# A change to a kernel

A Trainium2 kernel in raw Bass. Each change is traced through the code before it is run; then its result is given, and at the end why.

## The inputs

From the reference program:

~~~python
D_MODEL = 1024
BATCH = 1
SEQ = 512
DEPTH = 1
MLA_HEADS = 8
MLA_NOPE = 64
MLA_ROPE = 32
MLA_V = 64
MLA_QK = MLA_NOPE + MLA_ROPE
MLA_Q_RANK = 384
MLA_KV_RANK = 256
ROPE_THETA = 10000.0
NSA_HEADS = 8
NSA_KV_HEADS = 2
NSA_GROUP = NSA_HEADS // NSA_KV_HEADS
NSA_HEAD_DIM = 64
N_BRANCH = 3
CMP_BLOCK = 32
CMP_STRIDE = 16
CMP_HIDDEN = 128
SEL_BLOCK = 64
SEL_TOP_N = 16
WINDOW = 512
FORCE_SCORE = 1e4
REL_BUCKETS = 32
REL_MAX_DIST = 128
D_FF = 4 * D_MODEL
Q_BLOCK = 128
SEL_Q_BLOCK = 64
EPS = 1e-6
MLA_OUT = MLA_HEADS * MLA_V
NSA_OUT = NSA_HEADS * NSA_HEAD_DIM
MIX_WIDTH = MLA_OUT + NSA_OUT
IN_SPLIT_SIZES = (MLA_Q_RANK, MLA_KV_RANK, MLA_ROPE, NSA_HEADS * NSA_HEAD_DIM,
                  2 * N_BRANCH * NSA_KV_HEADS * NSA_HEAD_DIM, N_BRANCH * NSA_HEADS)
D_IN = sum(IN_SPLIT_SIZES)
kernel_name = "hymba_mla_nsa_hybrid_block"
_drawn_inputs = setup_inputs
def setup_inputs(seed: int = 0) -> dict:
    key = jax.random.key(seed)
    ks = jax.random.split(key, 21)
    L = DEPTH
    def nrm(k, shape, scale):
        return jax.random.normal(k, shape, jnp.float32) * scale
    def gain(k, shape):
        return 1.0 + 0.01 * jax.random.normal(k, shape, jnp.float32)
    return {
        "x": nrm(ks[0], (BATCH, SEQ, D_MODEL), 1.0),
        "ln1_g": gain(ks[1], (L, D_MODEL)),
        "w_in": nrm(ks[2], (L, D_MODEL, D_IN), D_MODEL ** -0.5),
        "mla_cq_norm_g": gain(ks[3], (L, MLA_Q_RANK)),
        "mla_ckv_norm_g": gain(ks[4], (L, MLA_KV_RANK)),
        "mla_w_uq": nrm(ks[5], (L, MLA_Q_RANK, MLA_HEADS * MLA_QK), MLA_Q_RANK ** -0.5),
        "mla_w_ukv": nrm(ks[6], (L, MLA_KV_RANK, MLA_HEADS * (MLA_NOPE + MLA_V)), MLA_KV_RANK ** -0.5),
        "mla_q_gain": gain(ks[7], (L, MLA_QK)),
        "mla_k_gain": gain(ks[8], (L, MLA_QK)),
        "nsa_q_gain": gain(ks[9], (L, NSA_HEAD_DIM)),
        "nsa_k_gain": gain(ks[10], (L, N_BRANCH, NSA_HEAD_DIM)),
        "nsa_cmp_pe": nrm(ks[11], (L, 2, CMP_BLOCK, NSA_HEAD_DIM), 0.1),
        "nsa_cmp_w1": nrm(ks[12], (L, 2, CMP_BLOCK * NSA_HEAD_DIM, CMP_HIDDEN), (CMP_BLOCK * NSA_HEAD_DIM) ** -0.5),
        "nsa_cmp_w2": nrm(ks[13], (L, 2, CMP_HIDDEN, NSA_HEAD_DIM), CMP_HIDDEN ** -0.5),
        "rel_bias": nrm(ks[14], (REL_BUCKETS, NSA_HEADS), 0.5),
        "grp_norm_mla": gain(ks[15], (L, MLA_OUT)),
        "grp_norm_nsa": gain(ks[16], (L, NSA_OUT)),
        "w_o": nrm(ks[17], (L, MIX_WIDTH, D_MODEL), MIX_WIDTH ** -0.5),
        "ln2_g": gain(ks[18], (L, D_MODEL)),
        "w_up": nrm(ks[19], (L, D_MODEL, D_FF), D_MODEL ** -0.5),
        "w_down": nrm(ks[20], (L, D_FF, D_MODEL), D_FF ** -0.5),
    }
def setup_inputs(seed=0):
    import zlib
    import numpy as np
    out = dict(_drawn_inputs(seed))
    spreads = {}
    factors = {'ln1_g': 4.749,
     'mla_cq_norm_g': 8.0,
     'mla_ckv_norm_g': 7.623,
     'mla_q_gain': 8.0,
     'mla_k_gain': 8.0,
     'nsa_q_gain': 8.0,
     'nsa_k_gain': 8.0,
     'grp_norm_mla': 8.0,
     'grp_norm_nsa': 8.0,
     'ln2_g': 7.643}
    for name, (base, spread) in spreads.items():
        noise = np.random.default_rng([zlib.crc32(name.encode()), seed]).standard_normal(out[name].shape)
        drawn = base * np.exp(spread * noise) if base else spread * noise
        out[name] = __import__('jax').numpy.asarray(drawn.astype(out[name].dtype))
    for name, factor in factors.items():
        out[name] = (out[name] * factor).astype(out[name].dtype)
    return out
~~~

## The kernel

This version passes the check below. Parts that the changes do not touch are left out, as marked.

~~~python
from contextlib import ExitStack
import concourse.bass as bass
import numpy as np
from concourse import mybir
F32 = mybir.dt.float32
F32R = mybir.dt.float32r
ALU = mybir.AluOpType
ACT = mybir.ActivationFunctionType
AX = mybir.AxisListType
P = 128
D_MODEL, SEQ, D_FF = 1024, 512, 4096
NT = SEQ // P
KD = D_MODEL // P
HEADS = 8
NOPE, ROPE, QK, VD = 64, 32, 96, 64
Q_RANK, KV_RANK = 384, 256
HD = 64
# ... lines 18 to 20 left out
BUCKETS, MAX_DIST = 32, 128
# ... lines 22 to 25 left out
IN_BLOCKS = {
# ... lines 27 to 32 left out
BLOCK_COLS = {b: sum(n for _, n in cols) for b, cols in IN_BLOCKS.items()}
# ... lines 34 to 49 left out
    for half in range(2):
# ... lines 51 to 56 left out
SPLIT_AT = {n: m for m, n in enumerate(n for n, p in enumerate(PIECES) if p[3])}
SPLITS = list(SPLIT_AT)
NEAR = 640
FAR = SEQ + SEQ - CMP_STRIDE
FAR_LEAST = CMP_STRIDE * (NC - 1) + CMP_BLOCK - 1
VEC = NEAR + FAR
# ... lines 63 to 66 left out
    def mark(self, key=0):
        self.count += self.step
        self.known[self.name, key] = self.count
        return self.sem, self.step
    def at(self, key=0):
        return self.sem, self.known.get((self.name, key), self.step)
# ... lines 73 to 78 left out
QK_ROWS = [(b, t) for b in ("uq", "ukv") for t in range(NT)]
# ... lines 80 to 105 left out
def last_user(piece):
# ... lines 107 to 112 left out
        return (*what, i)
    if what[0] == "down":
# ... lines 115 to 124 stand in the diff
        SPLIT_AT_UNIT.setdefault(N_MLA + 58, []).append(_n)
    elif _g in (("nq", NT - 1), ("nkv", NT - 1)):
        SPLIT_AT_UNIT.setdefault(1 + unit_of(ROWS.index(_g), PIECES[SPLITS[_m]][1]), []).append(_n)
    elif _g in _early:
        SPLIT_AFTER.setdefault(DENSE[DENSE.index(_g) - 1], []).append(_n)
# ... lines 130 to 134 left out
for _name, _n in (("ident", P), ("mask", SEQ), ("rope", NT * 64), ("g_q", QK), ("g_k", QK), ("g_nq", HD), ("g_nk", 3 * HD),
                  ("pe", 2 * CMP_BLOCK // 2), ("w2", 2 * HD), ("rel", HEADS)):
    if _name == "rel":
        CONST_LOADED = _at
    CONST_AT[_name] = (_at, _n)
    _at += _n
CONST_COLS = _at
def build(nc, a, out, known):
    with ExitStack() as ctx:
        base = (nc.sbuf_base + 63) // 64 * 64
        top = [base]
        def place(name, cols, dt=F32, at=None, parts=P):
            off = top[0] if at is None else at
            if at is None:
                top[0] += cols * 4
            assert off + cols * 4 <= nc.sbuf_usable_end, (name, off)
            return nc.alloc_sbuf_tensor_at(name, [parts, cols], dt, offset=off)[:, :]
# ... lines 152 to 159 left out
        act_hi = place("act_hi", KD * SEQ, F32R).rearrange("p (k s) -> p k s", k=KD)
        act_lo = place("act_lo", KD * SEQ, F32R).rearrange("p (k s) -> p k s", k=KD)
        r_mla = top[0]
# ... lines 163 to 182 left out
        square = place("square", 512)
# ... lines 184 to 186 left out
        consts = place("consts", CONST_COLS)
        kr = place("kr", NT * ROPE).rearrange("p (t n) -> p t n", t=NT)
        gates = place("gates", NT * 24).rearrange("p (t n) -> p t n", t=NT)
        stats = place("stats", 384)
# ... lines 191 to 197 stand in the diff
        onehot = place("onehot", VEC, at=r_mk + 2560, parts=33)
        bias_vec = place("bias_vec", VEC, at=r_mk + 2560 + VEC * 4, parts=8)
        c_hi = place("c_hi", 5 * SEQ, F32R, at=r_bias).rearrange("p (k s) -> p k s", k=5)
        c_lo = place("c_lo", 5 * SEQ, F32R, at=r_bias + 5 * SEQ * 4).rearrange("p (k s) -> p k s", k=5)
        ln_row = place("ln_row", 2 * D_MODEL, at=r_work).rearrange("p (b n) -> p b n", b=2)
        ln_sq = place("ln_sq", D_MODEL, at=r_work + 8192)
        ln2_row = place("ln2_row", 2 * D_MODEL, at=r_mk).rearrange("p (b n) -> p b n", b=2)
# ... lines 205 to 219 left out
        gain_ln2 = place("gain_ln2", D_MODEL, at=r_nk)
# ... lines 221 to 229 left out
        def const(name, parts=P):
            at, n = CONST_AT[name]
            return consts[0:parts, at:at + n]
# ... lines 233 to 235 left out
        def stat(n):
            stat_at[0] += n
            assert stat_at[0] <= 384
            return stats[:, stat_at[0] - n:stat_at[0]]
        ss_ln, rs_ln = stat(NT), stat(NT)
        ss_c, rs_c, ss_kr = stat(2 * NT), stat(2 * NT), stat(NT)
        ss_row, rs_row = stat(16), stat(16)
        neg_max = stat(8 * 2)
        den, rden = stat(8 * 4), stat(8 * 4)
# ... lines 245 to 250 stand in the diff
        x_in = [signal(f"x_in{t}", 16) for t in range(NT)]
        raw_in = [signal(f"raw_in{s}", 16) for s in range(RAW)]
        ident_in = signal("ident_in", 16)
        consts_in, gain1_in, gainc_in = signal("consts_in", 16), signal("gain1_in", 16), signal("gainc_in", 16)
        onehot_in, vec_out = signal("onehot_in", 16), signal("vec_out", 16)
# ... lines 256 to 259 left out
        dense_done, turned = signal("dense_done"), signal("turned")
        scores, half_scored, mixed = signal("scores"), signal("half_scored"), signal("mixed")
        pair_hi, pair_lo = signal("pair_hi"), signal("pair_lo")
        squares, copied, turn_hi = signal("squares"), signal("copied"), signal("turn_hi")
        probs, relu_done, a_hi_done = signal("probs"), signal("relu_done"), signal("a_hi_done")
        act_pt, exp_small = signal("act_pt"), signal("exp_small")
        summed, scaled, turn_lo = signal("summed"), signal("scaled"), signal("turn_lo")
        lows, dve_pt, o_used = signal("lows"), signal("dve_pt"), signal("o_used")
        mixed_last = signal("mixed_last")
        dve_step, x2_done, sq_done, a_lo_done = signal("dve_step"), signal("x2_done"), signal("sq_done"), signal("a_lo_done")
        y_done = signal("y_done")
        rsqrt_done, pool_step, roped = signal("rsqrt_done"), signal("pool_step"), signal("roped")
        o_summed, mix_done = signal("o_summed"), signal("mix_done")
        vec_dram = nc.dram_tensor("bias_by_distance", [HEADS, VEC], F32, kind="Internal").ap()
        def bank_of(kind, key):
            return known.get(("bank", kind, key), 0)
# ... lines 276 to 280 left out
        def used_by(n):
            what, i, _, _ = PIECES[n]
            last = {"uq": Q_RANK // P, "ukv": KV_RANK // P, "wo": 2}.get(what, 4)
            if what[0] == "up":
                return dense_done.at((*what, i))
            if what[0] == "down":
                return mixed.at((*what, NT - 1)) if i == UP_HALF // 2 - 1 else piece_used.at(n)
            if i % last < last - 1:
                return piece_used.at(n)
# ... lines 290 to 295 stand in the diff
            return tiles[:, :, ::-1]
        block = ctx.enter_context(nc.Block())
        @block.sync
# ... lines 299 to 312 stand in the diff
                    sp.dma_start(out[t * P:(t + 1) * P, c * 512:(c + 1) * 512],
                                 x[:, t, c * 512:(c + 1) * 512]).then_inc(*y_out.mark((t, c)))
            sp.wait_ge(*y_out.at((NT - 1, 1)))
        @block.gpsimd
        def _(pool):
            pool.memset(half_neg, -0.5).then_inc(*pool_step.mark("half"))
# ... lines 319 to 325 stand in the diff
                n = in_.shape[1]
                pool.tensor_tensor(out_, in_, half_neg[0:in_.shape[0], 0:n], ALU.pow).then_inc(*rsqrt_done.mark(key))
            pool.wait_ge(*pool_step.at("half"))
# ... lines 329 to 334 stand in the diff
            pool.wait_ge(*pool_step.at("gq"))
            for name, tab in (("g_q", tab_q), ("g_k", tab_k)):
                g = const(name)
                for n, lo, hi in ((0, 0, NOPE), (NOPE, NOPE, QK), (QK, NOPE + 16, QK), (QK + 16, NOPE, NOPE + 16)):
                    w = hi - lo
                    gain = g[:, lo:hi].unsqueeze(1).to_broadcast([P, NT, w])
                    if n == 0:
                        ins = pool.tensor_scalar(tab[:, :, 0:w], gain, 1.0, 1.0, ALU.mult, ALU.mult)
# ... lines 343 to 350 stand in the diff
                    rsqrt((b, t), rs_c[:, c * NT + t:c * NT + t + 1], ss_c[:, c * NT + t:c * NT + t + 1], width)
            def head_rsqrt(name, t):
# ... lines 353 to 355 left out
                if name == "ukv":
                    pool.tensor_scalar(ss, ss, ss_kr[:, t:t + 1], 1.0, ALU.add, ALU.mult).then_inc(*pool_step.mark(("kr", t)))
                    pool.wait_ge(*pool_step.at(("kr", t)))
                rsqrt((name, t), rs, ss, QK)
            def rotate(name, t):
# ... lines 361 to 365 left out
                if i:
                    pool.wait_ge(*roped.at(QK_ROWS[i - 1]))
                pool.wait_ge(*scaled.at((name, t)))
                for lo, src in ((0, NOPE + 16), (16, NOPE)):
                    sin = tab[:, t, QK + lo:QK + lo + 16].unsqueeze(1).to_broadcast([P, HEADS, 16])
                    ins = pool.tensor_tensor(tmp[:, :, lo:lo + 16], row[:, :, src:src + 16], sin, ALU.mult)
                ins.then_inc(*pool_step.mark(("rot", name, t)))
                pool.wait_ge(*pool_step.at(("rot", name, t)))
                pool.wait_ge(*dve_step.at(("gain", name, t)))
                pool.tensor_tensor(fin[:, :, NOPE:QK], fin[:, :, NOPE:QK], tmp, ALU.add).then_inc(*roped.mark((name, t)))
            head_rsqrt(*QK_ROWS[0])
            for i, key in enumerate(QK_ROWS):
# ... lines 378 to 383 stand in the diff
            for b in ("nq", "nkv"):
# ... lines 385 to 395 left out
            def mix_row_of(g, t):
                pool.wait_ge(*squares.at(("mix", g, t)))
# ... lines 398 to 406 left out
                pool.tensor_scalar(mix_row[:, i % 2, :], src, rs_mix[:, at:at + 1], 1.0, ALU.mult, ALU.mult).then_inc(*pool_step.mark(("scaled", g, t)))
# ... lines 408 to 428 left out
            def ln2_rsqrt(t):
                pool.wait_ge(*squares.at(("ln2", t)))
# ... lines 431 to 435 left out
            ln2_rsqrt(1)
# ... lines 437 to 443 stand in the diff
                act.wait_ge(*raw_in[n % RAW].at(n))
                if m >= RING:
                    act.wait_ge(*used_by(SPLITS[m - RING]))
                act.activation(w_hi[:, m % RING, 0:width], raw[:, n % RAW, 0:width], ACT.Copy).then_inc(*hi_done.mark(n))
            def after(group):
                for n in SPLIT_AFTER.get(group, ()):
                    split_hi(n)
            def to_hi(key, dst, cols, width):
                act.wait_ge(*turned.at(key))
                src = TD[bank_of("T", key)][:, 0:cols * width].rearrange("p (k s) -> p k s", k=cols)
                if key[0] == "mix":
                    src = backwards(src)
                act.activation(dst, src, ACT.Copy).then_inc(*turn_hi.mark(key))
            def ln1_square(t):
                act.wait_ge(*x_in[t].at())
                if t:
                    act.wait_ge(*squares.at(("ln1", t - 1)))
                act.activation(ln_sq, x[:, t, :], ACT.Square, accum_out=ss_ln[:, t:t + 1]).then_inc(*squares.mark(("ln1", t)))
            def ln1_his(t):
# ... lines 463 to 502 stand in the diff
                src = TD[bank_of("T", key)][0:QK, :].rearrange("p (h s) -> p h s", h=4)
                if name == "uq":
                    src = backwards(src)
                dst = m_q[0:QK, t, 4 * half:4 * half + 4, :] if name == "uq" else m_k[0:QK, 4 * half:4 * half + 4, t * P:(t + 1) * P]
                act.activation(dst, src, ACT.Copy).then_inc(*copied.mark(("turned", key)))
            for i, (name, t) in enumerate(QK_ROWS):
# ... lines 509 to 511 left out
                src = [D[bank_of("D", (name, t, c))][:, 0:4 * w].rearrange("p (h n) -> p h n", h=4) for c in range(2)]
                if (name, t) == ("ukv", 1):
                    act.wait_ge(*vec_out.at())
# ... lines 515 to 522 stand in the diff
                        act.wait_ge(*summed.at(QK_ROWS[i - 1]))
                    act.activation(sq[:, 4 * c:4 * c + 4, :], src[c][:, :, 0:n], ACT.Square).then_inc(*squares.mark((name, t, c)))
                for c in range(2):
                    if i >= 2:
                        act.wait_ge(*roped.at(QK_ROWS[i - 2]))
                    if name == "ukv":
                        act.activation(m_v[:, t, 4 * c * VD:(4 * c + 4) * VD].rearrange("p (h n) -> p h n", h=4),
# ... lines 530 to 535 stand in the diff
                kind, t, h = UNITS[n]
                nk = 2 * P if kind == "cmp" else (t + 1) * P
                act.wait_ge(*lows.at(n))
                if n >= 2:
                    act.wait_ge(*turned.at(("p", n - 2)))
                if kind == "cmp":
                    act.activation(p_buf[:, n % 2, 0:nk], s_buf[:, n % 2, 0:nk], ACT.Exp, scale=-1.0).then_inc(*probs.mark(n))
                else:
                    m, d = (h + 8 * out_of(n)) % 16, h + 8 * (out_of(n) % 4)
                    act.activation(p_buf[:, n % 2, 0:nk], s_buf[:, n % 2, 0:nk], ACT.Exp, scale=-1.0,
                                   bias=neg_max[:, m:m + 1], accum_out=den[:, d:d + 1]).then_inc(*probs.mark(n))
            def pt_out(n):
                kind, t, h = UNITS[n]
                nk = 2 * P if kind == "cmp" else (t + 1) * P
                act.wait_ge(*turned.at(("p", n)))
# ... lines 551 to 553 left out
            def row_in(key):
# ... lines 555 to 563 left out
                before = (b, t - 1) if t else ("nq", NT - 1) if b == "nkv" else None
# ... lines 565 to 702 left out
        def _(dve):
            def split_lo(n):
                m, width = SPLIT_AT[n], PIECES[n][2]
                dve.wait_ge(*hi_done.at(n))
                dve.tensor_tensor(w_lo[:, m % RING, 0:width], raw[:, n % RAW, 0:width],
                                  w_hi[:, m % RING, 0:width].bitcast(F32), ALU.subtract).then_inc(*lo_done.mark(n))
            def after(group):
                for n in SPLIT_AFTER.get(group, ()):
                    split_lo(n)
            def to_lo(key, dst, hi, cols):
                dve.wait_ge(*turn_hi.at(key))
                src = TD[bank_of("T", key)][:, 0:cols * P].rearrange("p (k s) -> p k s", k=cols)
# ... lines 715 to 746 stand in the diff
            def latent_row(name, t):
                lo, hi, c = (0, Q_RANK, t) if name == "cq" else (Q_RANK, Q_RANK + KV_RANK, NT + t)
                dve.wait_ge(*rsqrt_done.at((name, t)))
# ... lines 750 to 771 stand in the diff
                                  AX.X, ALU.add).then_inc(*summed.mark((name, t)))
                after((name, t, 1))
            def head_rows(name, t):
                n, tab = (QK, tab_q) if name == "uq" else (NOPE, tab_k)
# ... lines 776 to 778 left out
                dve.wait_ge(*rsqrt_done.at((name, t)))
                dve.wait_ge(*copied.at((name, t, 1)))
                if name == "ukv":
                    dve.wait_ge(*copied.at(("kr", t)))
                    dve.tensor_tensor(row[:, :, NOPE:], kr[:, t, :].unsqueeze(1).to_broadcast([P, HEADS, ROPE]),
                                      rs.unsqueeze(2).to_broadcast([P, HEADS, ROPE]), ALU.mult)
                dve.tensor_tensor(row[:, :, 0:n], row[:, :, 0:n], rs.unsqueeze(2).to_broadcast([P, HEADS, n]),
                                  ALU.mult).then_inc(*scaled.mark((name, t)))
                before = (name, t - 1) if t else ("uq", NT - 1) if name == "ukv" else None
                if before:
                    dve.wait_ge(*turned.at((*before, 1)))
                if t == 0:
                    dve.wait_ge(*pool_step.at("g_q" if name == "uq" else "g_k"))
                dve.wait_ge(*scaled.at((name, t)))
# ... lines 793 to 803 stand in the diff
                bank = S[n % 2]
# ... lines 805 to 830 left out
                dve.tensor_copy(pt_buf[:, n % 2, 0:nk], TD[bank_of("T", ("p", n))][:, 0:nk]).then_inc(*dve_pt.mark(n))
# ... lines 832 to 908 left out
            def pair_los(n):
                if n - 1 in PAIR_KEYS:
# ... lines 911 to 913 left out
                    for g in range(2):
                        ps = slice(64 * g, 64 * g + 64)
                        for half in range(2):
                            ins = dve.tensor_tensor(act_lo[64 * half:64 * half + 64, 4 + g:8:2, cols], n_k[ps, :, cols],
# ... lines 918 to 975 left out
                    dve.tensor_copy(gates, TD[bank_of("T", "gates")][:, 0:NT * 24].rearrange("p (t n) -> p t n", t=NT)).then_inc(*dve_step.mark("gates"))
# ... lines 977 to 982 left out
                    dve.tensor_copy(bias_c[:, :, g, :], TD[bank_of("T", ("bc", g))].rearrange("p (t n) -> p t n", t=NT)).then_inc(*dve_step.mark(("bc", g)))
# ... lines 984 to 1038 left out
                dve.tensor_tensor(xs, D[bank_of("D", ("wo", g, t, c))], xs, ALU.add).then_inc(*x2_done.mark((g, t, c)))
            last = len(UNITS)
            dve.wait_ge(*bias_in.at())
            for n in range(N_MLA, last + 9):
# ... lines 1043 to 1065 left out
                if done >= N_MLA and done < last and UNITS[done][0] == "cmp":
                    mix_lows(1, UNITS[done][1])
# ... lines 1068 to 1087 stand in the diff
                for f in range(UP_HALF):
                    dve.wait_ge(*relu_done.at((half, f)))
                    if f >= 2 or half:
                        dve.wait_ge(*a_lo_done.at((half, f - 2) if f >= 2 else (0, UP_HALF - 2 + f)))
                    dve.tensor_tensor(sq_b[:, f % 2, :], relu_b[:, f % 2, :], relu_b[:, f % 2, :], ALU.mult).then_inc(*sq_done.mark((half, f)))
# ... lines 1093 to 1106 left out
        def _(pe):
            bank_users = {"D": [], "T": []}
            def take(kind, key, freed_by):
                users = bank_users[kind]
                if len(users) >= 2:
                    sig, k = users[-2]
                    pe.wait_ge(*sig.at(k))
                known["bank", kind, key] = len(users) % 2
                users.append((sig_key := freed_by))
                return (D if kind == "D" else T)[(len(users) - 1) % 2]
            def three(dst, act_cols, n, w_cols, start, stop):
                a_h, a_l = act_cols
                w_h, w_l = w_cols
                pe.matmul(dst, a_h, w_h, start=start, stop=False)
                pe.matmul(dst, a_h, w_l, start=False, stop=False)
                return pe.matmul(dst, a_l, w_h, start=False, stop=stop)
            def piece(what, i):
                n = PIECE_AT[what, i]
                pe.wait_ge(*lo_done.at(n))
                m = SPLIT_AT[n] % RING
                return w_hi[:, m, :], w_lo[:, m, :]
            def used(ins, what, i):
                ins.then_inc(*piece_used.mark(PIECE_AT[what, i]))
            def turn(key, tiles, freed_by, kind="T", step=P):
                bank = take(kind, key, freed_by)
                if kind == "D":
                    known["bank", "T", key] = 2 + known["bank", "D", key]
                for i, tile in enumerate(tiles):
                    k, m = tile.shape
# ... lines 1136 to 1144 stand in the diff
                n = BLOCK_COLS[block_]
                key = (block_, t)
# ... lines 1147 to 1154 stand in the diff
                        k = 2 * i + j
                        ins = three(dst, (act_hi[:, k, t * P:(t + 1) * P], act_lo[:, k, t * P:(t + 1) * P]), n,
                                    (h[:, j * n:(j + 1) * n], l[:, j * n:(j + 1) * n]), k == 0, k == KD - 1)
                    if i < 3 and t == NT - 1:
                        used(ins, block_, i)
                if pieces[-1] == 3:
                    ins.then_inc(*dense_done.mark(key))
            def expand(name, t, c):
                k0, kn, w = (0, 3, 4 * QK) if name == "uq" else (3, 2, 4 * (NOPE + VD))
                key = (name, t, c)
                dst = take("D", key, (copied, key))[:, 0:w]
                pe.wait_ge(*turn_lo.at(("cq" if name == "uq" else "ckv", t)))
                for k in range(kn):
                    h, l = piece(name, k)
                    ins = three(dst, (c_hi[:, k0 + k, t * P:(t + 1) * P], c_lo[:, k0 + k, t * P:(t + 1) * P]), w,
                                (h[:, c * w:(c + 1) * w], l[:, c * w:(c + 1) * w]), k == 0, k == kn - 1)
                    if t == NT - 1 and c == 1 and k < kn - 1:
                        used(ins, name, k)
                ins.then_inc(*dense_done.mark(key))
            def turn_heads(name, t):
                pe.wait_ge(*roped.at((name, t)))
# ... lines 1176 to 1207 stand in the diff
                kind, t, h = UNITS[n]
                nk = (t + 1) * P
                bank = S[n % 2]
                if n >= 2:
                    pe.wait_ge(*(dve_step.at(("c0", UNITS[n - 2][1])) if UNITS[n - 2][0] == "cmp" else lows.at(n - 2)))
                if kind == "mla":
                    if h % 4 == 0:
                        pe.wait_ge(*copied.at(("turned", ("ukv", t, h // 4))))
# ... lines 1216 to 1420 left out
def shape_constants():
    p = np.arange(P)
    mask = np.where(SEQ - 1 - p[:, None] - np.arange(SEQ)[None, :] >= 0, 0.0, MASKED).astype(np.float32)
    half = ROPE // 2
# ... lines 1425 to 1429 left out
    onehot = np.zeros((BUCKETS + 1, VEC), np.float32)
    onehot[t5_bucket(dist), np.arange(VEC)] = -1.0
    onehot[:, dist < 0] = 0.0
    onehot[BUCKETS, dist < 0] = 1.0
    return np.eye(P, dtype=np.float32), mask, rope.reshape(P, -1), onehot
def kernel(**inputs):
# ... lines 1436 to 1438 left out
    rows = lambda *gs: np.ascontiguousarray(np.broadcast_to(np.concatenate([g.reshape(-1) for g in gs])[None, :], (P, sum(g.size for g in gs))))
# ... lines 1440 to 1446 left out
        elif what in ("uq", "ukv"):
# ... lines 1448 to 1460 left out
    ident, mask, rope, onehot = shape_constants()
    pe = v["nsa_cmp_pe"][0].reshape(2, CMP_BLOCK // 2, P).transpose(2, 0, 1).reshape(P, -1)
    w2 = v["nsa_cmp_w2"][0].transpose(1, 0, 2).reshape(P, -1)
    consts = np.concatenate([ident, mask, rope, rows(v["mla_q_gain"]), rows(v["mla_k_gain"]), rows(v["nsa_q_gain"]),
                             rows(v["nsa_k_gain"]), pe, w2], axis=1)
# ... lines 1466 to 1472 stand in the diff
    known = {}
    for _ in range(2):
        nc = bacc.Bacc("TRN2", target_bir_lowering=False, num_devices=1)
        ins = {k: nc.dram_tensor(k, x.shape, mybir.dt.from_np(x.dtype), kind="ExternalInput").ap() for k, x in arrays.items()}
# ... lines 1477 to 1480 left out
~~~

## The check

Each version is built for the chip and then run in the instruction-level simulator with its race detector on. The run must end, and the outputs must be finite and agree with the reference within bounds. A version can fail by a data race, a semaphore race, a deadlock, NaN or inf, wrong values, a read of memory that it has not written, or a refusal by the build. The simulator fills memory that was never written with NaN and refuses most reads of bytes that still belong to an earlier tile.

## Change 1, to the kernel above

~~~diff
--- before.py
+++ after.py
@@ -115,10 +115,13 @@
         return (*what, i)
     return (what, NT - 1)
 SPLIT_AFTER, SPLIT_AT_UNIT = {}, {}
-_early = (("cq", NT - 1), ("ckv", NT - 1), ("uq", NT - 1, 1), ("ukv", NT - 1, 1))
+_early = (("uq", NT - 1, 1), ("ukv", NT - 1, 1))
+_named = (("cq", NT - 1), ("ckv", NT - 1))
 for _m, _n in enumerate(SPLITS[RING:]):
     _g = last_user(SPLITS[_m])
     _what = PIECES[_n][0]
+    if _g in _named:
+        continue
     if _what == "wo":
         SPLIT_AT_UNIT.setdefault(N_MLA + WO_SPLIT[PIECES[_n][1]], []).append(_n)
     elif _g == ("wo", 0, NT - 1, 1):
@@ -191,7 +194,7 @@
         tab_q = place("tab_q", NT * 128, at=r_onsa).rearrange("p (t n) -> p t n", t=NT)
         tab_k = place("tab_k", NT * 128, at=r_onsa + 2048).rearrange("p (t n) -> p t n", t=NT)
         o_mla = place("o_mla", NT * 512, at=r_mla).rearrange("p (t n) -> p t n", t=NT)
-        gain_ln1 = place("gain_ln1", D_MODEL, at=r_mla)
+        gain_row = place("gain_row", D_MODEL, at=r_mla, parts=1)
         c_row = place("c_row", NT * (Q_RANK + KV_RANK), at=r_mla + 4096).rearrange("p (t n) -> p t n", t=NT)
         r_mk = r_mla + NT * HEADS * P * 4
         gain_c = place("gain_c", Q_RANK + KV_RANK, at=r_mk)
@@ -245,6 +248,7 @@
         half_neg = stat(8)
         ss_mix, rs_mix = stat(2 * NT), stat(2 * NT)
         pe_col, kc_ss, kc_rs = stat(2), stat(1), stat(1)
+        ones = stat(P)[0:1, :]
         banks = [psum(f"bank{i}") for i in range(8)]
         D, T, S, O = banks[0:2], banks[2:4], banks[4:6], banks[6:8]
         TD = T + D
@@ -290,6 +294,10 @@
             return dense_done.at(last_user(n))
         def up_bank(half, f):
             return ((S + O) if half == 0 else (D + T))[f % 4]
+        def cq_bank(t):
+            return (S + O)[t]
+        def ckv_bank(t):
+            return (D + O)[t]
         def down_banks(half, c):
             return (D + T) if (half + c) % 2 == 0 else (S + O)
         def backwards(tiles):
@@ -299,14 +307,17 @@
         def _(sp):
             def load_x(t):
                 sp.dma_start(x[:, t, :], a["x"][t * P:(t + 1) * P, :]).then_inc(*x_in[t].mark())
-            load_x(0)
-            load_x(1)
+            sp.dma_start(gain_row, a["gain_ln1"]).then_inc(*gain1_in.mark())
             for n, (what, i, width, split) in enumerate(PIECES):
-                if n in (1, 2):
-                    load_x(n + 1)
+                if n < NT:
+                    load_x(n)
                 if n >= RAW:
                     sp.wait_ge(*raw_free(n - RAW))
                 sp.dma_start(raw[:, n % RAW, 0:width], a["weights"][n, :, 0:width]).then_inc(*raw_in[n % RAW].mark(n))
+                if n == 3:
+                    sp.dma_start(gain_c, a["gain_c"]).then_inc(*gainc_in.mark())
+                if n == 4:
+                    sp.dma_start(consts[:, P:CONST_LOADED], a["consts"][:, P:]).then_inc(*consts_in.mark())
             for t in range(NT):
                 for c in range(2):
                     sp.wait_ge(*y_done.at((t, c)))
@@ -319,7 +330,6 @@
             pool.memset(consts[0:33, CONST_AT["rel"][0]:CONST_AT["rel"][0] + 8], MASKED).then_inc(*pool_step.mark("rel0"))
             pool.wait_ge(*pool_step.at("rel0"))
             pool.dma_start(const("rel", 32), a["rel_bias"]).then_inc(*onehot_in.mark("rel"))
-            pool.dma_start(onehot, a["onehot"]).then_inc(*onehot_in.mark("table"))
             def rsqrt(key, out_, in_, width, after=None):
                 pool.tensor_scalar(in_, in_, 1.0 / width, EPS, ALU.mult, ALU.add).then_inc(*pool_step.mark(("ms", key)))
                 pool.wait_ge(*pool_step.at(("ms", key)))
@@ -329,6 +339,7 @@
             for t in range(NT):
                 pool.wait_ge(*squares.at(("ln1", t)))
                 rsqrt(("ln1", t), rs_ln[:, t:t + 1], ss_ln[:, t:t + 1], D_MODEL)
+            pool.dma_start(onehot, a["onehot"]).then_inc(*onehot_in.mark("table"))
             pool.wait_ge(*consts_in.at())
             pool.tensor_scalar(const("g_q"), const("g_q"), -float(QK) ** -0.5, 1.0, ALU.mult, ALU.mult).then_inc(*pool_step.mark("gq"))
             pool.tensor_scalar(const("g_nq"), const("g_nq"), -float(HD) ** -0.5, 1.0, ALU.mult, ALU.mult).then_inc(*pool_step.mark("gnq"))
@@ -343,8 +354,6 @@
                     else:
                         ins = pool.tensor_tensor(tab[:, :, n:n + w], gain, rope[:, :, n - NOPE:n - NOPE + w], ALU.mult)
                 ins.then_inc(*pool_step.mark(name))
-            pool.wait_ge(*dve_step.at("vec3"))
-            pool.dma_start(vec_dram, bias_vec).then_inc(*vec_out.mark())
             for c, (b, width) in enumerate((("cq", Q_RANK), ("ckv", KV_RANK))):
                 for t in range(NT):
                     pool.wait_ge(*squares.at((b, t)))
@@ -378,6 +387,9 @@
                 if i + 1 < len(QK_ROWS):
                     head_rsqrt(*QK_ROWS[i + 1])
                 rotate(*key)
+                if i == 2:
+                    pool.wait_ge(*dve_step.at("vec3"))
+                    pool.dma_start(vec_dram, bias_vec).then_inc(*vec_out.mark())
             pool.wait_ge(*vec_out.at())
             pool.wait_ge(*dense_done.at(("ukv", NT - 1, 1)))
             pool.dma_start(bias, bass.AP(vec_dram.tensor, 0, [[1, P], [VEC, HEADS], [1, SEQ]])).then_inc(*bias_in.mark())
@@ -437,7 +449,6 @@
             ln2_rsqrt(0)
         @block.scalar
         def _(act):
-            act.dma_start(gain_ln1, a["gain_ln1"]).then_inc(*gain1_in.mark())
             act.dma_start(ident, a["consts"][:, 0:P]).then_inc(*ident_in.mark())
             def split_hi(n):
                 m, width = SPLIT_AT[n], PIECES[n][2]
@@ -463,40 +474,49 @@
                 for half in range(2):
                     to_hi(("ln1", t, half), act_hi[:, 4 * half:4 * half + 4, t * P:(t + 1) * P], 4, P)
             ln1_square(0)
-            ln1_square(1)
-            act.dma_start(consts[:, P:CONST_LOADED], a["consts"][:, P:]).then_inc(*consts_in.mark())
-            act.dma_start(gain_c, a["gain_c"]).then_inc(*gainc_in.mark())
             split_hi(SPLITS[0])
-            split_hi(SPLITS[1])
-            ln1_his(0)
-            ln1_square(2)
-            split_hi(SPLITS[2])
-            ln1_his(1)
-            split_hi(SPLITS[3])
-            ln1_square(3)
-            ln1_his(2)
-            ln1_his(3)
+            for t in range(1, NT):
+                ln1_square(t)
+                ln1_his(t - 1)
+                split_hi(SPLITS[t])
+            ln1_his(NT - 1)
             split_hi(SPLITS[4])
-            for t in range(NT):
+            def cq_out(t):
                 key = ("cq", t)
                 act.wait_ge(*dense_done.at(key))
-                bank = D[bank_of("D", key)]
                 if t:
                     act.wait_ge(*squares.at(("cq", t - 1)))
-                act.activation(square[:, 0:Q_RANK], bank[:, 0:Q_RANK], ACT.Square, accum_out=ss_c[:, t:t + 1]).then_inc(*squares.mark(key))
-                act.activation(c_row[:, t, 0:Q_RANK], bank[:, 0:Q_RANK], ACT.Copy).then_inc(*copied.mark(key))
-                after(key)
-            for t in range(NT):
+                act.activation(square[:, 0:Q_RANK], cq_bank(t)[:, 0:Q_RANK], ACT.Square, accum_out=ss_c[:, t:t + 1]).then_inc(*squares.mark(key))
+                act.activation(c_row[:, t, 0:Q_RANK], cq_bank(t)[:, 0:Q_RANK], ACT.Copy).then_inc(*copied.mark(key))
+            def ckv_out(t):
                 key = ("ckv", t)
+                bank = ckv_bank(t)
                 act.wait_ge(*dense_done.at(key))
-                bank = D[bank_of("D", key)]
                 act.wait_ge(*squares.at(("ckv", t - 1) if t else ("cq", NT - 1)))
                 act.activation(square[:, KV_RANK:KV_RANK + ROPE], bank[:, KV_RANK:KV_RANK + ROPE], ACT.Square, accum_out=ss_kr[:, t:t + 1]).then_inc(*squares.mark(("kr", t)))
                 act.activation(square[:, 0:KV_RANK], bank[:, 0:KV_RANK], ACT.Square, accum_out=ss_c[:, NT + t:NT + t + 1]).then_inc(*squares.mark(key))
                 act.activation(kr[:, t, :], bank[:, KV_RANK:KV_RANK + ROPE], ACT.Copy).then_inc(*copied.mark(("kr", t)))
                 act.activation(c_row[:, t, Q_RANK:], bank[:, 0:KV_RANK], ACT.Copy).then_inc(*copied.mark(key))
-                after(key)
-                to_hi(("cq", t), c_hi[:, 0:3, t * P:(t + 1) * P], 3, P)
+            def latent_hi(name, t):
+                lo, n = (0, 3) if name == "cq" else (3, 2)
+                to_hi((name, t), c_hi[:, lo:lo + n, t * P:(t + 1) * P], n, P)
+            cq_out(0)
+            cq_out(1)
+            cq_out(2)
+            for m in (5, 6, 7):
+                split_hi(SPLITS[m])
+            cq_out(3)
+            split_hi(SPLITS[8])
+            latent_hi("cq", 0)
+            latent_hi("cq", 1)
+            split_hi(SPLITS[9])
+            latent_hi("cq", 2)
+            latent_hi("cq", 3)
+            split_hi(SPLITS[10])
+            split_hi(SPLITS[11])
+            for t in range(NT):
+                ckv_out(t)
+            split_hi(SPLITS[12])
             def turned_out(name, t, half):
                 key = (name, t, half)
                 act.wait_ge(*turned.at(key))
@@ -515,8 +535,6 @@
                 if i >= 3:
                     for half in range(2):
                         turned_out(*QK_ROWS[i - 3], half)
-                if name == "uq":
-                    to_hi(("ckv", t), c_hi[:, 3:5, t * P:(t + 1) * P], 2, P)
                 for c in range(2):
                     act.wait_ge(*dense_done.at((name, t, c)))
                     if i:
@@ -530,6 +548,8 @@
                                        src[c][:, :, NOPE:], ACT.Copy).then_inc(*copied.mark(("v", t, c)))
                     act.activation(row[:, 4 * c:4 * c + 4, 0:n], src[c][:, :, 0:n], ACT.Copy).then_inc(*copied.mark((name, t, c)))
                     after((name, t, c))
+                if name == "uq":
+                    latent_hi("ckv", t)
             for half in range(2):
                 turned_out(*QK_ROWS[-3], half)
             def exp_unit(n):
@@ -715,32 +735,32 @@
                 if key[0] == "mix":
                     src = backwards(src)
                 dve.tensor_tensor(dst, src, hi.bitcast(F32), ALU.subtract).then_inc(*turn_lo.mark(key))
-            def ln_rows(t, name, gain):
-                dve.wait_ge(*rsqrt_done.at((name, t)))
-                rows_ = ln_row if name == "ln1" else ln2_row
-                before = t - 2 if name == "ln1" else t + 2
-                if before in range(NT):
-                    dve.wait_ge(*turned.at((name, before, 1)))
-                dve.scalar_tensor_tensor(rows_[:, t % 2, :], x[:, t, :], rs_ln[:, t:t + 1], gain, ALU.mult, ALU.mult).then_inc(*scaled.mark((name, t)))
+            def ln1_rows(t):
+                dve.wait_ge(*rsqrt_done.at(("ln1", t)))
+                for half in range(2):
+                    cols = slice(512 * half, 512 * half + 512)
+                    if t == 0:
+                        dve.wait_ge(*turned.at(("gain", half)))
+                    if t >= 2:
+                        dve.wait_ge(*turned.at(("ln1", t - 2, half)))
+                    dve.scalar_tensor_tensor(ln_row[:, t % 2, cols], x[:, t, cols], rs_ln[:, t:t + 1], D[half],
+                                             ALU.mult, ALU.mult).then_inc(*scaled.mark(("ln1", t, half)))
+            def ln2_rows(t):
+                dve.wait_ge(*rsqrt_done.at(("ln2", t)))
+                if t + 2 < NT:
+                    dve.wait_ge(*turned.at(("ln2", t + 2, 1)))
+                dve.scalar_tensor_tensor(ln2_row[:, t % 2, :], x[:, t, :], rs_ln[:, t:t + 1], gain_ln2, ALU.mult, ALU.mult).then_inc(*scaled.mark(("ln2", t)))
             def ln_lows(t, name):
                 for half in range(2):
                     to_lo((name, t, half), act_lo[:, 4 * half:4 * half + 4, t * P:(t + 1) * P],
                           act_hi[:, 4 * half:4 * half + 4, t * P:(t + 1) * P], 4)
-            dve.wait_ge(*gain1_in.at())
-            ln_rows(0, "ln1", gain_ln1)
-            split_lo(SPLITS[0])
-            ln_rows(1, "ln1", gain_ln1)
-            split_lo(SPLITS[1])
-            ln_lows(0, "ln1")
-            split_lo(SPLITS[2])
-            ln_rows(2, "ln1", gain_ln1)
-            ln_lows(1, "ln1")
-            split_lo(SPLITS[3])
-            ln_rows(3, "ln1", gain_ln1)
-            ln_lows(2, "ln1")
-            ln_lows(3, "ln1")
+            dve.memset(ones, 1.0).then_inc(*dve_step.mark("ones"))
+            for t in range(NT):
+                ln1_rows(t)
+                split_lo(SPLITS[t])
+                ln_lows(t, "ln1")
             split_lo(SPLITS[4])
-            for j in range(4):
+            def vec_out_of(j):
                 lo, hi = 512 * j, min(512 * (j + 1), VEC)
                 dve.wait_ge(*turned.at(("vec", j)))
                 dve.tensor_copy(bias_vec[:, lo:hi], TD[bank_of("T", ("vec", j))][0:8, 0:hi - lo]).then_inc(*dve_step.mark(f"vec{j}"))
@@ -750,22 +770,31 @@
                 dve.wait_ge(*copied.at((name, t)))
                 dve.scalar_tensor_tensor(c_row[:, t, lo:hi], c_row[:, t, lo:hi], rs_c[:, c:c + 1], gain_c[:, lo:hi],
                                          ALU.mult, ALU.mult).then_inc(*scaled.mark((name, t)))
+            def latent_lo(name, t):
+                lo, n = (0, 3) if name == "cq" else (3, 2)
+                at = (slice(None), slice(lo, lo + n), slice(t * P, (t + 1) * P))
+                to_lo((name, t), c_lo[at], c_hi[at], n)
             dve.wait_ge(*gainc_in.at())
+            latent_row("cq", 0)
+            latent_row("cq", 1)
+            for m in (5, 6):
+                split_lo(SPLITS[m])
+            latent_row("cq", 2)
+            split_lo(SPLITS[7])
+            latent_row("cq", 3)
+            split_lo(SPLITS[8])
+            latent_lo("cq", 0)
+            latent_lo("cq", 1)
+            split_lo(SPLITS[9])
+            latent_lo("cq", 2)
+            latent_lo("cq", 3)
+            split_lo(SPLITS[10])
+            split_lo(SPLITS[11])
             for t in range(NT):
-                after(("cq", t))
-                if t:
-                    latent_row("cq", t - 1)
-            latent_row("cq", NT - 1)
-            for t in range(NT):
-                after(("ckv", t))
-                to_lo(("cq", t), c_lo[:, 0:3, t * P:(t + 1) * P], c_hi[:, 0:3, t * P:(t + 1) * P], 3)
-                if t:
-                    latent_row("ckv", t - 1)
-            latent_row("ckv", NT - 1)
+                latent_row("ckv", t)
+            split_lo(SPLITS[12])
             def head_sums(name, t):
                 n = QK if name == "uq" else NOPE
-                if name == "uq":
-                    to_lo(("ckv", t), c_lo[:, 3:5, t * P:(t + 1) * P], c_hi[:, 3:5, t * P:(t + 1) * P], 2)
                 after((name, t, 0))
                 dve.wait_ge(*squares.at((name, t, 1)))
                 dve.tensor_reduce(ss_row[:, 8 * (t % 2):8 * (t % 2) + 8], qk_sq[:, 0:HEADS * n].rearrange("p (h n) -> p h n", h=HEADS),
@@ -793,11 +822,16 @@
                 dve.tensor_tensor(fin, row, tab[:, t, 0:QK].unsqueeze(1).to_broadcast([P, HEADS, QK]),
                                   ALU.mult).then_inc(*dve_step.mark(("gain", name, t)))
             head_sums(*QK_ROWS[0])
+            latent_lo("ckv", 0)
+            vec_out_of(0)
             for i, key in enumerate(QK_ROWS):
                 if i + 1 < len(QK_ROWS):
                     head_sums(*QK_ROWS[i + 1])
                 if i + 1 < len(QK_ROWS):
                     head_rows(*key)
+                if i + 1 < NT:
+                    latent_lo("ckv", i + 1)
+                    vec_out_of(i + 1)
             def low_unit(n):
                 kind, t, h = UNITS[n]
                 b, nk = n % 2, (t + 1) * P
@@ -1068,20 +1102,20 @@
                 for t in (3, 2):
                     if n - N_MLA == LN2_AT[t][1]:
                         dve.wait_ge(*gain2_in.at())
-                        ln_rows(t, "ln2", gain_ln2)
+                        ln2_rows(t)
                     if n - N_MLA == LN2_AT[t][2]:
                         ln_lows(t, "ln2")
             dve.wait_ge(*rsqrt_done.at(("mix", 1, 0)))
             dve.wait_ge(*turned.at(("mix", 1, 2)))
             dve.scalar_tensor_tensor(mix_row[:, 1, :], o_nsa[:, 0, :], rs_mix[:, NT:NT + 1], gain_grp[:, 512:1024],
                                      ALU.mult, ALU.mult).then_inc(*mixed_last.mark())
-            ln_rows(1, "ln2", gain_ln2)
+            ln2_rows(1)
             mix_lows(1, 0)
             ln_lows(1, "ln2")
             residual(1, 0, 0)
             after(("wo", 1, 0, 0))
             residual(1, 0, 1)
-            ln_rows(0, "ln2", gain_ln2)
+            ln2_rows(0)
             after(("wo", 1, 0, 1))
             ln_lows(0, "ln2")
             for half in range(2):
@@ -1136,9 +1170,12 @@
                     ins = pe.transpose(bank[0:m, i * step:i * step + k], tile, ident[0:k, 0:k])
                 ins.then_inc(*turned.mark(key))
             def turn_ln(name, t, kind="T"):
-                pe.wait_ge(*scaled.at((name, t)))
                 rows_ = ln_row if name == "ln1" else ln2_row
                 for half in range(2):
+                    if name == "ln1":
+                        pe.wait_ge(*scaled.at((name, t, half)))
+                    elif half == 0:
+                        pe.wait_ge(*scaled.at((name, t)))
                     turn((name, t, half), [rows_[:, t % 2, (4 * half + k) * P:(4 * half + k + 1) * P] for k in range(4)],
                          (turn_lo, (name, t, half)), kind=kind)
             def project(block_, t, pieces=range(4)):
@@ -1147,8 +1184,6 @@
                 if pieces[0] == 0:
                     take("D", key, (copied, key))
                 dst = D[known["bank", "D", key]][:, 0:n]
-                if block_ == "cq":
-                    pe.wait_ge(*turn_lo.at(("ln1", t, 1)))
                 for i in pieces:
                     h, l = piece(block_, i)
                     for j in range(2):
@@ -1176,32 +1211,66 @@
                 for half in range(2):
                     turn((name, t, half), [qk_out[:, (4 * half + h) * QK:(4 * half + h + 1) * QK] for h in range(4)],
                          (copied, ("turned", (name, t, half))))
-            pe.wait_ge(*ident_in.at())
-            turn_ln("ln1", 0)
-            turn_ln("ln1", 1)
-            project("cq", 0)
-            turn_ln("ln1", 2)
-            project("cq", 1)
-            turn_ln("ln1", 3)
-            pe.wait_ge(*onehot_in.at("table"))
-            for j in range(4):
-                lo, hi = 512 * j, min(512 * (j + 1), VEC)
-                bank = take("T", ("vec", j), (dve_step, f"vec{j}"))
-                pe.matmul(bank[0:8, 0:hi - lo], const("rel", 33), onehot[:, lo:hi], start=True, stop=True).then_inc(*turned.mark(("vec", j)))
-            project("cq", 2)
-            project("cq", 3)
+            def latent_part(name, i, t):
+                n = BLOCK_COLS[name]
+                dst = (cq_bank if name == "cq" else ckv_bank)(t)[:, 0:n]
+                pe.wait_ge(*turn_lo.at(("ln1", t, 1)))
+                if name == "ckv" and i == 0:
+                    if t < 2:
+                        take("D", ("ckv", t), (copied, ("ckv", t)))
+                    else:
+                        pe.wait_ge(*copied.at(("cq", t)))
+                h, l = piece(name, i)
+                for j in range(2):
+                    k = 2 * i + j
+                    ins = three(dst, (act_hi[:, k, t * P:(t + 1) * P], act_lo[:, k, t * P:(t + 1) * P]), n,
+                                (h[:, j * n:(j + 1) * n], l[:, j * n:(j + 1) * n]), k == 0, k == KD - 1)
+                if i == 3:
+                    ins.then_inc(*dense_done.mark((name, t)))
+                elif t == NT - 1:
+                    used(ins, name, i)
             def turn_latent(name, t):
                 lo, n = (0, 3) if name == "cq" else (Q_RANK, 2)
                 pe.wait_ge(*scaled.at((name, t)))
                 turn((name, t), [c_row[:, t, lo + k * P:lo + (k + 1) * P] for k in range(n)], (turn_lo, (name, t)))
-            for t in range(NT):
-                project("ckv", t)
-                turn_latent("cq", t)
+            def vec(j):
+                lo, hi = 512 * j, min(512 * (j + 1), VEC)
+                bank = take("T", ("vec", j), (dve_step, f"vec{j}"))
+                pe.matmul(bank[0:8, 0:hi - lo], const("rel", 33), onehot[:, lo:hi], start=True, stop=True).then_inc(*turned.mark(("vec", j)))
+            pe.wait_ge(*gain1_in.at())
+            pe.wait_ge(*dve_step.at("ones"))
+            for half in range(2):
+                bank = take("D", ("gain", half), (scaled, ("ln1", NT - 1, half)))
+                pe.matmul(bank, ones, gain_row[:, 512 * half:512 * half + 512], start=True, stop=True).then_inc(*turned.mark(("gain", half)))
+            pe.wait_ge(*ident_in.at())
+            turn_ln("ln1", 0)
+            latent_part("cq", 0, 0)
+            turn_ln("ln1", 1)
+            latent_part("cq", 1, 0)
+            latent_part("cq", 0, 1)
+            latent_part("cq", 1, 1)
+            turn_ln("ln1", 2)
+            latent_part("cq", 2, 0)
+            latent_part("cq", 2, 1)
+            for i in range(3):
+                latent_part("cq", i, 2)
+            turn_ln("ln1", 3)
+            for t in range(3):
+                latent_part("cq", 3, t)
+            for i in range(4):
+                latent_part("cq", i, 3)
+            for i in range(4):
+                for t in range(NT):
+                    latent_part("ckv", i, t)
+                turn_latent("cq", i)
             for i in range(len(QK_ROWS)):
+                for c in range(2):
+                    expand(*QK_ROWS[i], c)
                 if i < NT:
                     turn_latent("ckv", i)
-                for c in range(2):
-                    expand(*QK_ROWS[i], c)
+                    if i == 0:
+                        pe.wait_ge(*onehot_in.at("table"))
+                    vec(i)
                 if i >= 2:
                     turn_heads(*QK_ROWS[i - 2])
             def score_unit(n):
@@ -1466,7 +1535,7 @@
     assert consts.shape[1] == CONST_LOADED
     arrays = {
         "x": v["x"][0], "weights": weights, "consts": consts, "onehot": onehot, "rel_bias": v["rel_bias"],
-        "gain_ln1": rows(v["ln1_g"]), "gain_c": rows(v["mla_cq_norm_g"], v["mla_ckv_norm_g"]),
+        "gain_ln1": v["ln1_g"].reshape(1, -1), "gain_c": rows(v["mla_cq_norm_g"], v["mla_ckv_norm_g"]),
         "gain_grp": rows(v["grp_norm_mla"], v["grp_norm_nsa"]), "gain_ln2": rows(v["ln2_g"]),
     }
     arrays = {k: np.ascontiguousarray(x) for k, x in arrays.items()}
~~~

### Trace

1. Hunks in order.
 - `_named` drops the groups (cq,3) and (ckv,3) from the automatic split placement.
 - `gain_row` is [1,1024] at `r_mla`, replacing `gain_ln1`.
 - `ones = stat(P)[0:1, :]` takes 128 columns of `stats`.
 - `cq_bank` and `ckv_bank` name S, O and D banks.
 - SP gains the gain and constant loads, and the x loads are interleaved with the weights.
 - Pool moves the `onehot` DMA, and moves the `vec_out` DMA after `rotate` at i == 2.
 - ACT's early order is rewritten, and `latent_hi("ckv", t)` moves to the end of row t.
 - DVE gets `ln1_rows` reading the gain from `D[half]`, explicit split order, and `latent_lo("ckv", ·)` and `vec_out_of` inside the head loop.
 - PE gets `latent_part`, the gain matmuls and `vec(i)` inside the expand loop.
 - The host passes `gain_ln1` as a single row.

2. Space of `stats`: 4+4, 8+8+4, 16+16, 16, 32+32 gives 140. Then 8, 16 and 4 give 168, and `ones` gives 296. The line `assert stat_at[0] <= 384` holds.

3. Gain broadcast. `pe.matmul(bank, ones, gain_row[...])` has K=1, M=128, N=512 in fp32, which fills one bank. PE waits `gain1_in` and `dve_step.at("ones")`, so both operands are written first. DVE reads x from SBUF and `D[half]` from PSUM, a single PSUM tensor, which the Trainium skill's PSUM page allows VectorE. `take("D", ("gain", 0))` and `("gain", 1)` are the first two D users, giving D[0] and D[1] as DVE assumes.

4. Are the gain banks overwritten too soon? The third D user is ckv 0; `users[-2]` is gain 0, freed by `scaled` (ln1,3,0). The fourth is ckv 1, freed by (ln1,3,1). Those are the last reads of each bank. The indices are again 0 and 1, matching `(D + O)[t]`. For t = 2 and 3, `pe.wait_ge(*copied.at(("cq", t)))` covers O[0] and O[1]. S[0] and S[1] are read by `cq_out` before `turn_latent("cq", ·)` can see `scaled`, well ahead of score unit 0. Each open accumulation has its own bank, so a `start` in one does not clear another.

5. LN1 order. DVE t=0: rows, `split_lo(SPLITS[0])`, lows. ACT: square 0, split 0, then square 1, his 0, split 1. `ln1_rows(2)` needs `turned` (ln1,0,half), which PE issues first. `turn_ln("ln1", 1)` takes T after `turn_lo` of ln1 0, and DVE reaches that before needing anything of `turn_ln` 1. No circle appears.

6. Explicit splits 5 to 12. With five splits placed by hand before the rest, a ring of five is suggested, though its defining line is left out. Split 5 then replaces cq piece 0, released by PE at t == 3 through `elif t == NT - 1`. ACT reaches it after `cq_out(2)`, whose matmuls precede that release on PE. Split 8 replaces cq piece 3 and follows `cq_out(3)`. Splits 9 to 12 replace the ckv pieces, which PE uses while ACT works through `latent_hi`. The raw ring is not visible.

7. The head loop merges two users of T, so its order is worked by hand. T users on PE, each `take` waiting on the second-last user:
 - i=0: ckv0 (waits cq2 `turn_lo`), vec0 (waits cq3 `turn_lo`).
 - i=1: ckv1 (waits `turn_lo` ckv0), vec1 (waits `dve_step` vec0).
 - i=2: ckv2 (waits `turn_lo` ckv1), vec2 (waits vec1), then `turn_heads(*QK_ROWS[0])`. Its half 0 finds users ending in ckv2, vec2, so `users[-2]` is `(turn_lo, ("ckv", 2))`; half 1 waits vec2.
 
 PE therefore cannot transpose head row 0 until DVE has done `latent_lo("ckv", 2)` and `vec_out_of(2)`.

8. DVE order against that:
 - before the loop: `head_sums` 0, `latent_lo("ckv", 0)`, `vec_out_of(0)`.
 - i=0: `head_sums` 1, `head_rows` 0, `latent_lo("ckv", 1)`, `vec_out_of(1)`.
 - i=1: `head_sums` 2, `head_rows("uq", 1)`, and only then `latent_lo("ckv", 2)`, `vec_out_of(2)`.
 
 In `head_rows("uq", 1)`, `before = (name, t - 1) if t` is ("uq", 0), and `dve.wait_ge(*turned.at((*before, 1)))` waits for the last transpose of head row 0.

9. Can the wait be met some other way? `turned` is a count that PE raises. The value recorded for (uq,0,1) lies two marks past vec2, namely (uq,0,0) and (uq,0,1). PE stands in `take` for (uq,0,0) and posts neither. `turn_lo` is marked only by DVE in `to_lo`, and the recorded count for ("ckv",2) belongs to the instruction behind DVE's wait. DVE executes its stream in order: the Trainium skill gives VectorE a strict FIFO. So DVE waits for PE, PE waits for DVE, on every schedule.

10. Is the point reached? `head_sums` 2 needs `squares` (uq,2,1). ACT row 2 needs PE `expand` of row 2, which precedes `turn_heads` 0, and `roped` (uq,0), which needs only `head_rows` 0 and Pool. `rsqrt` (uq,1) comes from Pool at i=0. All arrive, and DVE stops at the `turned` wait. The removed code ran `to_lo(("ckv", t), ...)` inside `head_sums("uq", t)`, so ckv 2 was freed before `head_rows` 1; the move to after `head_rows` is what closes the circle.

11. Remaining places. Pool's `pool.wait_ge(*dve_step.at("vec3"))` at i == 2 would be a consequence, since DVE never gets there. `bias_vec` and `onehot` lie within the 16 KiB after `r_mk` (2560 + 2·6592 = 15744 bytes), and ACT's `vec_out` wait at ("ukv", 1) precedes the first `m_k` copy at i=7. No earlier race shows in the printed lines.

12. Weighing: the circle between `turn_heads` of ("uq",0) and `head_rows` of ("uq",1) is certain and independent of timing. The expected result is a run that stops with PE waiting on `turn_lo` for ckv 2 and DVE waiting on `turned` for (uq,0,1).

Verdict before the run: it deadlocks (chance of passing: 3 in 100).

### Result

The version deadlocked.

~~~text
DeadlockException: Deadlock detected!
simulate(): machine quiescent with 26 timeline(s) still parked — deadlock:
  core 0 I-149: parked on SemWait { wait: SyncWait { sync_type: semaphore, id: 119, ant_name: Some("lo_done"), wait_mode: sem_ge_imm, wait_value: Some(14), wait_reg: None }, receive_overhead_ns: 0 }
  core 0 I-2042: parked on SemWait { wait: SyncWait { sync_type: semaphore, id: 123, ant_name: Some("turned"), wait_mode: sem_ge_imm, wait_value: Some(22), wait_reg: None }, receive_overhead_ns: 11 }
  core 0 I-3825: parked on SemWait { wait: SyncWait { sync_type: semaphore, id: 139, ant_name: Some("turn_lo"), wait_mode: sem_ge_imm, wait_value: Some(15), wait_reg: None }, receive_overhead_ns: 29 }
  core 0 I-427: parked on SemWait { wait: SyncWait { sync_type: semaphore, id: 144, ant_name: Some("dve_step"), wait_mode: sem_ge_imm, wait_value: Some(5), wait_reg: None }, receive_overhead_ns: 35 }
[cut]
~~~

## Trying a fix

Step 9 of the trace holds: `turned` 22 is (uq,0,1), awaited by DVE, and `turn_lo` 15 is ckv 2, awaited by PE. `dve_step` 5 is Pool behind ("gain","uq",1). Row i+1's latent and vec evacuations must precede `head_rows` i. The message is cut.

~~~diff
--- before.py
+++ after.py
@@ -828,9 +828,9 @@
                 if i + 1 < len(QK_ROWS):
                     head_sums(*QK_ROWS[i + 1])
-                if i + 1 < len(QK_ROWS):
-                    head_rows(*key)
                 if i + 1 < NT:
                     latent_lo("ckv", i + 1)
                     vec_out_of(i + 1)
+                if i + 1 < len(QK_ROWS):
+                    head_rows(*key)
             def low_unit(n):
                 kind, t, h = UNITS[n]
~~~

DVE now frees ckv 2 and vec 2 before waiting for (uq,0,1), and ckv 3 and vec 3 before (uq,1,1). `latent_hi("ckv", i + 1)` needs only `roped` of row i-1, whose `head_rows` is already past, so no new circle forms. Pool's vec3 wait is met before `head_rows` 2. No space changes. The remaining risk is a later race in left-out lines around `bias_vec` or the split order, which the deadlock hid. Chance of passing: 82 in 100.

The patched version passed the check.

The pass confirms that the patch cures the circle; no chip was run. The cause's "must precede `head_rows` i" is false for i = 0, where `before` is None. There the patch swaps two groups of DVE instructions although no circle required it. The forecast's "needs only `roped` of row i-1" is false: ACT also waits for `summed`, `dense_done` and `turned`. The concern about left-out lines was a guess.

## Why change 1 failed

The rule comes from the code: a bank's freeing instruction must not stand behind a wait for that bank's next use, or for anything that the producer issues after that use. Here ckv 2 and (uq,0,0) share one bank; (uq,0,1), which DVE awaits, is in the other bank and comes after (uq,0,0) on PE. In the original kernel `to_lo(("ckv", t), ...)` inside `head_sums` freed ckv 2 before `head_rows` 1, and the vec copies preceded the loop.

A chip (not run) would hang as well: the semaphore waits are cyclic, and the Trainium skill makes VectorE's queue strict FIFO.

The trace in hindsight. Steps 7 to 9 decided it: the T users were counted in order, and DVE's wait was placed ahead of the release.

One step is false. Step 11 says "Pool's `pool.wait_ge(*dve_step.at("vec3"))` at i == 2 would be a consequence". Pool does not reach that line: `rotate("uq", 1)` at i = 1 already waits for `dve_step` 5, and vec3 would be 8.

Step 6 rested on the left-out ring length and raw ring, and step 11's "16 KiB after `r_mk`" on left-out lines too. The patched version completes with those splits and that placement, so the checker raises no objection to them.

To carry over. When uses of a two-bank rotation are interleaved in a new order, list the bank's users on the producer and check that the consumer engine frees each one before any wait that needs, directly or through another engine, the next user of the same bank or anything the producer issues after it.
